# A change to a kernel

A Trainium2 kernel in raw Bass. Each change is traced through the code before it is run; then its result is given, and at the end why.

## The inputs

From the reference program:

~~~python
D_MODEL = 1024
BATCH = 1
SEQ = 512
DEPTH = 1
SSD_EXPAND = 2
D_INNER = SSD_EXPAND * D_MODEL
SSD_HEAD_DIM = 64
SSD_HEADS = D_INNER // SSD_HEAD_DIM
SSD_GROUPS = 8
SSD_STATE = 128
SSD_CONV = 5
SSD_CHUNK = 128
CONV_DIM = D_INNER + 2 * SSD_GROUPS * SSD_STATE
ATTN_HEAD_DIM = 64
ATTN_Q_HEADS = D_MODEL // ATTN_HEAD_DIM
ATTN_KV_HEADS = 4
ATTN_WIDTH = ATTN_Q_HEADS * ATTN_HEAD_DIM
KV_WIDTH = ATTN_KV_HEADS * ATTN_HEAD_DIM
WINDOW = 128
BLOCK = 128
N_BUCKETS = 32
MAX_DISTANCE = 128
D_FF = 4 * D_MODEL
EPS = 1e-6
IN_SPLITS = (D_INNER, CONV_DIM, 2 * SSD_HEADS, ATTN_WIDTH, KV_WIDTH, KV_WIDTH, 2 * D_MODEL)
N_IN = sum(IN_SPLITS)
DEPTH_2 = 2
N_A_LAYERS = DEPTH_2 // 2
N_B_LAYERS = DEPTH_2 - N_A_LAYERS
CHUNK = 128
A_WIDTH = 2 * D_MODEL
A_GROUPS = 8
A_GROUP_CH = A_WIDTH // A_GROUPS
HEAD_DIM = 64
N_Q_HEADS = D_MODEL // HEAD_DIM
N_KV_HEADS = 4
Q_PER_KV = N_Q_HEADS // N_KV_HEADS
B_WIDTH = N_Q_HEADS * HEAD_DIM
KV_WIDTH_2 = N_KV_HEADS * HEAD_DIM
def setup_inputs(seed=0):
    out = dict(first_inputs(seed))
    for name, value in second_inputs(seed + 1).items():
        if name != "x":
            out[name + "_2"] = value
    return out
def setup_inputs(seed=0):
    import zlib
    import numpy as np
    out = dict(_drawn_inputs(seed))
    spreads = {}
    factors = {'attn_sink': 8.0, 'a_ln_g_2': 3.626, 'a_ln_b_2': 8.0}
    for name, (base, spread) in spreads.items():
        noise = np.random.default_rng([zlib.crc32(name.encode()), seed]).standard_normal(out[name].shape)
        drawn = base * np.exp(spread * noise) if base else spread * noise
        out[name] = __import__('jax').numpy.asarray(drawn.astype(out[name].dtype))
    for name, factor in factors.items():
        out[name] = (out[name] * factor).astype(out[name].dtype)
    return out
~~~

## The kernel

This version passes the check below. Parts that the changes do not touch are left out, as marked.

~~~python
from contextlib import ExitStack
import math
import numpy as np
import concourse.bass as bass
from concourse import mybir
F32 = mybir.dt.float32
FR = mybir.dt.float32r
ALU = mybir.AluOpType
ACT = mybir.ActivationFunctionType
AX = mybir.AxisListType
P = 128
TOK = 512
NT = TOK // P
DM = 1024
KT = DM // P
NCOL = 512
DI = 2048
G = 8
R = 4
HP = 64
GW = R * HP
NH = G * R
NQ = 16
# ... lines 24 to 32 stand in the diff
                  ("conv_w", 160), ("conv_b", 32), ("d_skip", 32), ("a_log", 64), ("dt_bias", 64),
                  ("sink1", 16), ("sink2", 16), ("b_s", 8), ("b_gate", 16)):
    PC[_name] = _n
# ... lines 36 to 39 left out
class Chain:
    def __init__(self, eng, sem):
        self.eng, self.sem, self.n, self.i, self.n0, self.per = eng, sem, 0, None, 0, 0
# ... lines 43 to 47 left out
    def count(self, ins):
# ... lines 49 to 58 left out
def two_blocks(nc, d, out):
    ctx = ExitStack()
    with ctx:
        map_start = (nc.sbuf_base + 31) // 32 * 32
        def at(name, offset, shape, dt=F32):
            return nc.alloc_sbuf_tensor_at(name, shape, dt, offset=map_start + offset)
        def sem(name):
            return ctx.enter_context(nc.semaphore(name))
        KB = 1024
        A0, B0, W0, RAW0, X0, R0, C0 = 0, 32 * KB, 96 * KB, 128 * KB, 144 * KB, 160 * KB, 198 * KB
        a_hi = at("a_hi", A0, [P, KT, TOK], FR)
        a_lo = at("a_lo", A0 + 16 * KB, [P, KT, TOK], FR)
        w_hi = at("w_hi", W0, [P, KT, NCOL], FR)
        w_lo = at("w_lo", W0 + 16 * KB, [P, KT, NCOL], FR)
        raw = at("raw", RAW0, [P, KT, NCOL])
        x_res = at("x_res", X0, [P, NT, DM])
# ... lines 75 to 89 left out
        def col(name, i, n=1):
            return par[:, PC[name] + i:PC[name] + i + n]
# ... lines 92 to 137 left out
        dist = at("dist", B0, [P, 256])
# ... lines 139 to 149 left out
        o2 = at("o2", B0 + 32 * KB, [P, NT, DM])
        b_hi = at("b_hi", B0, [P, KT, TOK], FR)
        b_lo = at("b_lo", B0 + 16 * KB, [P, KT, TOK], FR)
# ... lines 153 to 163 stand in the diff
        sz2 = at("sz2", R0 + 8 * KB, [P, NT, NCOL])
        ln_g = at("ln_g", R0 + 16 * KB, [P, DI])
        ln_b = at("ln_b", R0 + 24 * KB, [P, DI])
        wsT = at("wsT", R0 + 32 * KB, [P, G, P])
        junk2 = at("junk2", B0, [P, DI])
        ws_cur = at("ws_cur", R0 + 36 * KB, [P, 2, P])
        class Spare:
            def __init__(self, name, hi, lo):
                self.tiles_hi = [at(f"{name}_hi{k}", o, [P, NCOL], FR) for k, o in enumerate(hi)]
                self.tiles_lo = [at(f"{name}_lo{k}", o, [P, NCOL], FR) for k, o in enumerate(lo)]
            def hi(self, k):
                return self.tiles_hi[k][:, :]
            def lo(self, k):
# ... lines 177 to 187 stand in the diff
        step_done = sem("step_done")
        bank_full = sem("bank_full")
# ... lines 190 to 200 stand in the diff
            if k % 2 == 0:
                eng.wait_ge(raw_landed[k // 2], (p + 1) * 16)
            if not first:
                eng.wait_ge(step_done, (p - 1) * 8 + k + 1)
            eng.activation(w_hi[:, k, :], raw[:, k, :], ACT.Copy).then_inc(hi_done, 1)
        def make_lo(eng, p, k):
            eng.wait_ge(hi_done, p * 8 + k + 1)
            eng.tensor_tensor(w_lo[:, k, :], raw[:, k, :], w_hi[:, k, :].bitcast(F32),
                              ALU.subtract).then_inc(lo_done, 1)
        def spare_hi(eng, spare, p, k):
            if k % 2 == 0:
                eng.wait_ge(raw_landed[k // 2], (p + 1) * 16)
            eng.activation(spare.hi(k), raw[:, k, :], ACT.Copy).then_inc(hi_done, 1)
        def spare_lo(eng, spare, p, k):
            eng.wait_ge(hi_done, p * 8 + k + 1)
# ... lines 216 to 223 left out
        def main_step(eng, p, k, act_hi, act_lo, feature_major, og, first=True, last=True, free_wait=True,
                      before=None, after=None):
            eng.wait_ge(lo_done, p * 8 + k + 1)
            for m in range(4):
# ... lines 228 to 236 left out
                for n, (lhs, rhs) in enumerate(passes):
                    mm = eng.matmul(mb[m][:, :], lhs, rhs, start=(first and k == 0 and n == 0),
# ... lines 239 to 245 left out
        def part_step(eng, p, k, act_hi, act_lo, feature_major, og, part, first=True, last=True, spare=None):
            eng.wait_ge(lo_done, p * 8 + k + 1)
            wh = w_hi[:, k, :] if spare is None else spare.hi(k)
            wl = w_lo[:, k, :] if spare is None else spare.lo(k)
            t = slice(part[0] * P, part[-1] * P + P)
            end = part[-1] == NT - 1
            for m in range(4) if feature_major else part:
# ... lines 253 to 261 left out
                for n, (lhs, rhs) in enumerate(passes):
                    mm = eng.matmul(out, lhs, rhs, start=(first and k == 0 and n == 0), stop=(last and k == KT - 1 and n == 2))
# ... lines 264 to 268 left out
        def wait_full(eng, p, og, m):
            if m < 3:
                eng.wait_ge(bank_full, og * 3 + m + 1)
            else:
                eng.wait_ge(step_done, p * 8 + 8)
# ... lines 274 to 317 left out
            def at(self, i):
                return i % KT, slice(i // KT * 2 * P, i // KT * 2 * P + 2 * P)
# ... lines 320 to 343 left out
        norm_sq, norm_ms, norm_rs, norm_xn = sem("norm_sq"), sem("norm_ms"), sem("norm_rs"), sem("norm_xn")
# ... lines 345 to 390 left out
            def load_gain(self, eng):
                eng.dma_start(g_row[:, :], row_bcast(d[self.gain_row], 0, DM)).then_inc(res_gain, 16)
            def dve_take(self, eng, n, add=False, og=None, p=None, ms=range(NT)):
                og = self.og + n if og is None else og
                p = self.p + (n + 1) * self.np - 1 if p is None else p
                for m in ms:
                    wait_full(eng, p, og, m)
                    f = self.fb[:, m, n * NCOL:(n + 1) * NCOL]
                    if add:
                        eng.tensor_tensor(f, f, mb[m][:, :], ALU.add).then_inc(bank_free, 1)
                    else:
                        eng.tensor_copy(f, mb[m][:, :]).then_inc(bank_free, 1)
            def act_sq(self, eng, n, og=None, ms=range(NT)):
                og = self.og + n if og is None else og
                for m in ms:
                    i = n * NT + m
                    eng.wait_ge(bank_free, og * 4 + m + 1)
                    if i:
                        eng.wait_ge(res_sq, self.i * 2 * NT + i)
                    eng.activation(junk_q[:, :], self.fb[:, m, n * NCOL:(n + 1) * NCOL], ACT.Square,
                                   accum_out=small[:, self.s + i:self.s + i + 1]).then_inc(res_sq, 1)
# ... lines 412 to 443 left out
            def wait_new(self, eng, m):
                eng.wait_ge(res_new, self.i * NT + m + 1)
# ... lines 446 to 450 left out
        turned = sem("turned")
# ... lines 452 to 532 left out
        class Attention:
# ... lines 534 to 578 left out
            def dve_take_q(self, eng, j, ms):
                for m in ms:
                    for half in range(2):
                        rows, other = slice(half * HP, half * HP + HP), slice(HP - half * HP, 2 * HP - half * HP)
                        eng.wait_ge(q_hi, j * 8 + (self.b * 8 + 2 * m + half + 1))
                        lo = eng.scalar_tensor_tensor(self.q_hl[half][other, m, :], mb[m][rows, :], self.q_scale(j, half * 4 + m),
# ... lines 585 to 759 left out
        res1 = Residual(0, P_WO, O_WO, "post_mix", 4, 1)
        norm1 = RowNorm(1, None, junk, 12)
        op1 = HalfOperand("op1", x_res, [to_a(lambda k: col("pre_mlp", k))])
        res2 = Residual(1, 0, 0, "post_mlp", 4, 2)
        norm2 = RowNorm(2, None, junk, 12)
# ... lines 765 to 891 left out
            def add(m):
                if m < 3:
                    res.dve_wait_gain(dve, m)
                res.dve_add_one(dve, m)
                res.wait_new(dve, m)
# ... lines 897 to 943 left out
        f_act, f_sq, f_ready = sem("f_act"), sem("f_sq"), sem("f_ready")
        half_set = sem("half_set")
        ln_landed, ws_landed, ws_masked = sem("ln_landed"), sem("ws_landed"), sem("ws_masked")
# ... lines 947 to 952 left out
        def ao(k):
# ... lines 954 to 958 left out
        def y_dst(j, k, part):
            if not isinstance(j, int):
                return (b_hi, b_lo)[part][:, bass.ds(j * 4 + k, 1), :].rearrange("p o t -> p (o t)")
            return y2[:, k, part, :] if j == 2 else (a_hi, a_lo)[part][:, 4 + k, :]
        def y23(k):
            return (y_dst(2, k, 0), y_dst(2, k, 1)) if k < 4 else ao(k)
# ... lines 965 to 970 stand in the diff
            for m in range(NT):
                sp.wait_ge(x_landed[m], 16)
            for q in range(4):
# ... lines 974 to 983 stand in the diff
            sp.wait_ge(stored, 16 * NT)
        @block.gpsimd
        def _(pool):
# ... lines 987 to 996 left out
            pool.tensor_tensor(wdt[:, :, 1, :], wdt_raw[:, :, :], wdt[:, :, 0, :].bitcast(F32), ALU.subtract).then_inc(dt_w_lo, 1)
# ... lines 998 to 1036 left out
            norm_group(pool, 4)
            norm_group(pool, 5)
            with pool.Fori(P_SSD + 1, P_MLP) as p:
# ... lines 1040 to 1046 stand in the diff
            with pool.Fori(P_V + 1, P_UZ + 1) as p:
                for k in range(KT):
                    make_lo(pool, p, k)
# ... lines 1050 to 1062 left out
        def _(act):
            ch = Chain(act, act_chain)
            def hi(p, ks=range(KT), first=False):
                for k in ks:
                    make_hi(act, p, k, first)
            def load(dst, src, signal):
                act.dma_start(dst, src).then_inc(signal, 16)
# ... lines 1070 to 1271 left out
            for n in range(2):
# ... lines 1273 to 1281 left out
                for m in range(4):
                    act.wait_ge(bank_free, 4 * (O_GA + n) + m + 1)
                    act.activation(ga[:, 4 * n + m, :], ga[:, 4 * n + m, :], ACT.Tanh, scale=0.5).then_inc(ga_tanh, 1)
            def mix_round(k):
                act.wait_ge(ao_mul, k + 1)
                act.activation(a_hi[:, k, :], mix_t[:, k, :], ACT.Copy, scale=0.5).then_inc(mix_hi, 1)
# ... lines 1288 to 1293 left out
                mix_round(k)
            res1.load_gain(act)
# ... lines 1296 to 1335 stand in the diff
            for k in range(7):
                if k >= 1 and k <= NT:
# ... lines 1338 to 1342 left out
            def take_u(j):
                for m in range(4):
                    wait_full(act, j * 2 + P_UZ, j * 2 + O_UZ, m)
                    act.wait_ge(sp_y, one_up(j * 4))
                    act.activation(gu[:, m, :], mb[m][:, :], ACT.Gelu_apprx_tanh, scale=norm2.root(m)).then_inc(bank_free, 1)
            def take_z(j):
                for m in range(4):
                    wait_full(act, j * 2 + (P_UZ + 1), j * 2 + (O_UZ + 1), m)
# ... lines 1351 to 1411 left out
        def _(pe):
            def panel(p, og, operand, feature_major, ready=None, first=True, last=True, free_wait=True, aux=None, k_off=0):
                for k in range(KT):
                    if ready is not None:
                        pe.wait_ge(*ready(k))
                    h, l = operand(k + k_off)
                    main_step(pe, p, k, h, l, feature_major, og, first, last, free_wait)
                    if aux is not None:
                        aux(k)
            def tail_panel(p, og, operand, first=True, k_off=0, turn=None):
                for m in range(NT):
                    for k in range(KT):
                        h, l = operand(k + k_off)
                        part_step(pe, p, k, h, l, False, og, (m,), first, True)
                        if turn is not None and m == 3 and k >= 6:
                            op, norm = turn
                            for i in (2 * k - 12, 2 * k - 11):
                                op.pe(pe, i, norm)
            def head_panel(op, norm, p, og, operand, feature_major, spare, root_of=None):
                for i in range(2 * KT):
                    pe.wait_ge(op.ready, i * len(op.outs) + 1)
                    h, l = operand(i % KT)
                    part_step(pe, p, i % KT, h, l, feature_major, og, HALVES[i // KT], spare=spare)
                    if i + 4 < 2 * KT:
                        op.pe(pe, i + 4, norm)
                    if i == 14 and root_of is not None:
                        pe.wait_ge(norm_rs, root_of.i * NT + NT)
                        for m in range(NT):
                            row = pe.matmul(ab[0][:, m * P:(m + 1) * P], root_of.root(m).broadcast_to((P, P)), ident, start=True, stop=True)
                        row.then_inc(root_turned, 1)
# ... lines 1442 to 1540 left out
            for n in range(2):
                for kp in range(2):
# ... lines 1543 to 1547 left out
                    panel(P_SSD + 2 * n + kp, O_SSD + n, fo, True, ready=lambda k, kp=kp: (op_y.ready, 8 * kp + k + 1),
                          first=(kp == 0), last=(kp == 1), k_off=8 * kp, aux=under)
            def query_panel(p, og, operand, after, second=None, last_head=None):
# ... lines 1551 to 1558 left out
                for m in range(4):
                    for k in range(4, KT):
# ... lines 1561 to 1563 left out
                        for n, (lhs, rhs) in enumerate(((w_hi[:, k, c], h), (w_hi[:, k, c], l), (w_lo[:, k, c], h))):
                            mm = pe.matmul(mb[m][:, :], lhs, rhs, start=False, stop=(k == KT - 1 and n == 2))
# ... lines 1566 to 1597 left out
            pe.wait_ge(att_out, one_up(NQ))
            panel(P_GA + 1, O_GA + 1, ao, True, aux=lambda k: op_o1.pe(pe, [2 * k, 2 * k + 1]) if k < 4 else None)
            panel(P_AO, O_AO, bo, True, ready=lambda k: (op_o1.ready, k + 1))
# ... lines 1601 to 1621 stand in the diff
            def gmlp_under(j):
                def aux(k):
# ... lines 1624 to 1648 left out
            for n in range(2):
                for kp in range(2):
# ... lines 1651 to 1653 left out
                    panel(P_A2O + 2 * n + kp, O_A2O + n, y23 if kp else bo, False, first=(kp == 0), last=(kp == 1),
                          ready=(lambda k, kp=kp: (yt_ready, one_up(8 * kp + k + 1))), aux=gmlp_under(3) if (n, kp) == (0, 0) else None)
# ... lines 1656 to 1684 left out
        def _(dve):
# ... lines 1686 to 1724 left out
            def conv(g, taken, pair):
# ... lines 1726 to 1730 left out
                for k in (0, 1, 3, 4):
                    s = k - 2
                    o0, o1_, i0 = max(0, -s), TOK - max(0, s), max(0, s)
                    for m in two:
                        ch.wait(0 if k == 4 and m == two[1] else 1)
                        acc = u_acc[:, m, o0:o1_]
                        ins = dve.scalar_tensor_tensor(acc, u_raw[:, m, i0:i0 + o1_ - o0], tap(m, k), acc, ALU.mult, ALU.add)
# ... lines 1738 to 1768 left out
            def ssd_group(gp, half):
# ... lines 1770 to 1787 left out
                def take_off(i):
                    bank = (i + 1) % 2
                    dve.wait_ge(off_full, g * 3 + (i + 1))
                    for n in (2 * i, 2 * i + 1):
# ... lines 1792 to 1794 left out
                        ins = dve.tensor_tensor(off_t[:, n % 2, :].rearrange("p (r q) -> p r q", r=R), b, ec, ALU.mult)
# ... lines 1796 to 1820 left out
                for t2 in range(2):
# ... lines 1822 to 1825 left out
                    ins = dve.tensor_tensor(y2, y2, ab[t2][:, :].rearrange("p (c n) -> p c n", c=2), ALU.add)
# ... lines 1827 to 1884 left out
            for n in range(2):
                for m in range(NT):
# ... lines 1887 to 1890 left out
                    dve.scalar_tensor_tensor(gt[:, m, :], ga[:, 4 * n + m, :], 1.0, mb[m][:, :], ALU.add, ALU.mult).then_inc(bank_free, 1)
                for m in range(NT):
                    k = 4 * n + m
                    dve.wait_ge(bank_free, 4 * (O_AO + n) + m + 1)
                    dve.tensor_tensor(mix_t[:, k, :], mix_t[:, k, :], gt[:, m, :], ALU.add).then_inc(ao_mul, 1)
                for k in range(4 * n, 4 * n + 4):
                    dve.wait_ge(mix_hi, k + 1)
                    dve.scalar_tensor_tensor(a_lo[:, k, :], mix_t[:, k, :], 0.5, a_hi[:, k, :].bitcast(F32),
                                             ALU.mult, ALU.subtract).then_inc(mix_ready, 1)
            res1.dve_take(dve, 0)
            res1.dve_gain(dve, ch, 0)
# ... lines 1902 to 1926 stand in the diff
            ch(dve.tensor_tensor(s4[2], s4[2], s4[3], ALU.add))
            ch(dve.tensor_tensor(s4[0], s4[0], s4[2], ALU.add))
# ... lines 1929 to 1934 left out
            def v_norm_cols(c0):
                c = bass.ds(c0, NCOL)
                for m in range(NT):
                    part = vv[:, m, c]
                    ch.count(dve.scalar_tensor_tensor(part, part, small[:, 16 + m:17 + m], ln_g[:, c], ALU.add, ALU.mult))
                for m in range(NT):
                    ch.wait(NT - 1 - m)
                    part = vv[:, m, c]
# ... lines 1943 to 2006 left out
def shape_constants():
# ... lines 2008 to 2013 left out
    dd = P + i[:, None] - np.arange(256)[None, :]
    dist = np.where((dd >= 0) & (dd < P), dd, 1e33).astype(np.float32)
    return c, dist
def weight_stream(w):
    win = w["w_in"][0]
    panels = []
    def add(m, rows=0):
        m = m[rows:rows + DM]
        panels.append(m.reshape(4, 2, P, NCOL).transpose(0, 2, 1, 3).reshape(4, P, 2 * NCOL))
# ... lines 2023 to 2025 left out
    def col(m, i, n=NCOL):
        return m[:, i:i + n]
# ... lines 2028 to 2038 left out
        for kp in range(2):
            add(col(w["w_ssd_out"][0], n * NCOL), kp * DM)
    for j in range(2):
        add(q_cols(win[:, 6208:7232], j))
        add(col(win, 7744 + j * NCOL))
    for n in range(2):
        add(col(win, 8768 + n * NCOL))
# ... lines 2046 to 2057 stand in the diff
    for j in range(4):
        add(col(a_in, j * NCOL))
        add(col(a_in, 4096 + j * NCOL))
    for n in range(2):
        for kp in range(2):
            add(col(w["a_w_out_2"][0], n * NCOL), kp * DM)
    add(np.concatenate([w["w_k_2"], w["w_v_2"]], axis=1))
    b_in = w["b_w_in_2"][0]
    for j in range(2):
        add(q_cols(b_in[:, 0:1024], j))
# ... lines 2068 to 2075 stand in the diff
        par[:, PC[name]:PC[name] + v.shape[1]] = v
    for name, key in (("pre_mix", "pre_mix_norm"), ("pre_mlp", "pre_mlp_norm"), ("a_pre", "a_pre_g_2"), ("b_pre", "b_pre_g_2"), ("ssd_norm", "ssd_norm")):
        put(name, w[key][0].reshape(-1, P).T)
    put("kv_norm", w["kv_norm_g_2"].reshape(-1, P).T)
    tiles = [[2 * g, 2 * g + 1, 16 + g, 24 + g] for g in range(G)]
    order = np.array(tiles).ravel()
    cw = w["conv_w"][0, :, 0].reshape(5, 32, P)[:, order]
    put("conv_w", cw.transpose(2, 1, 0).reshape(P, 160))
    put("conv_b", w["conv_b"][0].reshape(32, P)[order].T)
    for name, v in (("d_skip", w["d_skip"][0]), ("a_log", w["a_log"][0].ravel()), ("dt_bias", w["dt_bias"][0].ravel()),
                    ("sink1", w["attn_sink"][0]), ("sink2", w["b_sinks_2"][0])):
        put(name, np.broadcast_to(v, (P, v.size)))
    put("b_s", w["a_b_s_2"][0].T)
    put("b_gate", w["b_gate"][0].reshape(16, P).T)
    return par
def kernel(**inputs):
    import concourse.bacc as _bacc
    from concourse.bass_utils import run_bass_kernel_spmd as _run
# ... lines 2094 to 2100 stand in the diff
        "a_post": w["a_post_g_2"][0], "b_post": w["b_post_g_2"][0], "ln_g": w["a_ln_g_2"][0], "ln_b": w["a_ln_b_2"][0],
        "w_s_t": w["a_w_s_2"][0].transpose(2, 0, 1).reshape(P, G * P),
    }
# ... lines 2104 to 2110 left out
~~~

## The check

Each version is built for the chip and then run in the instruction-level simulator with its race detector on. The run must end, and the outputs must be finite and agree with the reference within bounds. A version can fail by a data race, a semaphore race, a deadlock, NaN or inf, wrong values, a read of memory that it has not written, or a refusal by the build. The simulator fills memory that was never written with NaN and refuses most reads of bytes that still belong to an earlier tile.

## Change 1, to the kernel above

~~~diff
--- before.py
+++ after.py
@@ -24,9 +24,13 @@
 EPS = 1e-6
 NEG = -1.0e30
 P_X0, P_Z, P_KV, P_SSD, P_QG, P_GA, P_AO, P_WO = 0, 2, 12, 13, 17, 21, 23, 25
-P_MLP, P_V, P_UZ, P_A2O, P_KV2, P_QZ, P_BO, NPAN = 27, 43, 47, 55, 59, 60, 64, 66
+P_MLP, P_V, P_UZ, P_A2O, P_KV2, P_QZ, P_BO, NPAN = 27, 49, 53, 61, 65, 66, 70, 72
+P_IN = (27, 28, 29, 34, 35, 40, 41, 46)
+P_PAIR = (30, 36, 42)
+P_OUT = 47
+NSTREAM = 60
 O_X0, O_Z, O_KV, O_SSD, O_QG, O_GA, O_AO, O_WO = 0, 2, 12, 13, 15, 19, 21, 23
-O_MLP, O_V, O_UZ, O_A2O, O_KV2, O_QZ, O_BO = 25, 37, 41, 49, 51, 52, 56
+O_MLP, O_V, O_UZ, O_A2O, O_KV2, O_QZ, O_BO = 25, 35, 39, 47, 49, 50, 54
 PC = {}
 _n = 0
 for _name, _w in (("pre_mix", 8), ("pre_mlp", 8), ("a_pre", 8), ("kv_norm", 8), ("b_pre", 8), ("ssd_norm", 16),
@@ -153,11 +157,17 @@
         fb = at("fb", R0, [P, NT, DM])
         g_row = at("g_row", R0 + 16 * KB, [P, DM])
         junk = at("junk", R0 + 20 * KB, [P, DM])
-        relu = at("relu", R0 + 24 * KB, [P, 4, TOK])
         root_row = at("root_row", R0 + 36 * KB, [P, TOK])
         junk_q = at("junk_q", R0 + 24 * KB, [P, NCOL])
         f_hi = at("f_hi", B0, [P, 16, TOK], FR)
         f_lo = at("f_lo", B0 + 32 * KB, [P, 16, TOK], FR)
+        f_even = at("f_even", B0 + 32 * KB, [P, 4, TOK])
+        f_odd = at("f_odd", R0 + 24 * KB, [P, 4, TOK])
+        set1 = [at("set1_hi", B0, [P, 4, TOK], FR), at("set1_lo", B0 + 8 * KB, [P, 4, TOK], FR)]
+        set2 = [at("set2_hi", B0 + 16 * KB, [P, 4, TOK], FR), at("set2_lo", B0 + 24 * KB, [P, 4, TOK], FR)]
+        set3 = [at("set3_hi", B0 + 40 * KB, [P, 4, TOK], FR), at("set3_lo", B0 + 48 * KB, [P, 4, TOK], FR)]
+        set4 = [at("set4_hi", B0 + 56 * KB, [P, 4, 2 * P], FR), at("set4_lo", B0 + 60 * KB, [P, 4, 2 * P], FR)]
+        raw_x = at("raw_x", X0, [P, KT, NCOL])
         vv = at("vv", B0 + 32 * KB, [P, NT, DI])
         y2 = at("y2", B0 + 32 * KB, [P, NT, 4, TOK], FR)
         gu = at("gu", R0, [P, NT, NCOL])
@@ -177,11 +187,13 @@
                 return self.tiles_lo[k][:, :] if k < len(self.tiles_lo) else w_lo[:, k, :]
         NSP = 6
         spare1 = Spare("spare1", [B0 + (16 + 2 * k) * KB for k in range(KT)], [B0 + (48 + 2 * k) * KB for k in range(NSP)])
-        spare2 = Spare("spare2", [B0 + 2 * k * KB for k in range(KT)], [B0 + o * KB for o in (34, 36, 38, 42, 44, 46)])
+        spare2 = Spare("spare2", [B0 + o * KB for o in (34, 36, 38, 42, 44, 46, 50, 52)],
+                       [B0 + o * KB for o in (54, 58, 60, 62)] + [R0 + o * KB for o in (32, 34)])
         spare3 = Spare("spare3", [B0 + o * KB for o in (36, 38, 44, 46, 52, 54, 60, 62)], [R0 + (26 + 2 * k) * KB for k in range(NSP)])
         mb = [ctx.enter_context(nc.psum_tensor(f"main{m}", [P, 512], F32)) for m in range(4)]
         ab = [ctx.enter_context(nc.psum_tensor(f"aux{m}", [P, 512], F32)) for m in range(4)]
         rel_dram = nc.dram_tensor("rel_rows", (NQ, P * TOK), F32, kind="Internal").ap()
+        x_dram = nc.dram_tensor("x_rows", (NT, P, DM), F32, kind="Internal").ap()
         raw_landed = [sem(f"raw_landed{q}") for q in range(4)]
         hi_done = sem("hi_done")
         lo_done = sem("lo_done")
@@ -190,11 +202,11 @@
         bank_free = sem("bank_free")
         def one_up(count):
             return count + 1
-        def load_quarter(eng, p, q):
+        def load_quarter(eng, p, q, skipped=0):
             if isinstance(p, int):
-                src = d["w_stream"][p, q]
+                src = d["w_stream"][p - skipped, q]
             else:
-                src = d["w_stream"][bass.ds(p, 1), q].rearrange("o p n -> p (o n)")
+                src = d["w_stream"][bass.ds(p - skipped, 1), q].rearrange("o p n -> p (o n)")
             eng.dma_start(raw[:, 2 * q:2 * q + 2, :].rearrange("p k n -> p (k n)"), src) \
                .then_inc(raw_landed[q], 16)
         def make_hi(eng, p, k, first=False):
@@ -965,6 +977,35 @@
         def rel_bias(j):
             v = rel_dram[bass.ds(j * 8, 8), :]
             return bass.AP(rel_dram.tensor, v.offset + 127, [[TOK - 1, P], [P * TOK, 8], [1, 384]])
+        pair_landed = [sem(f"pair_landed{i}") for i in range(8)]
+        pair_sum = sem("pair_sum")
+        pair_full, pair_taken = sem("pair_full"), sem("pair_taken")
+        s3_done, s2_done, s1_done, s4_done = sem("s3_done"), sem("s2_done"), sem("s1_done"), sem("s4_done")
+        set_hi = [sem(f"set{n}_split") for n in range(1, 5)]
+        set_ready = [sem(f"set{n}_ready") for n in range(1, 5)]
+        x_kept, x_back = sem("x_kept"), sem("x_back")
+        FROM_A, FROM_C, FROM_B, FROM_D = 0, 4, 8, 12
+        PAIR_SRC = (FROM_A, FROM_C, FROM_A, FROM_A, FROM_B, FROM_D, FROM_C)
+        SUM3, SUM2, SUM4, SUM1 = 0, 2, 4, 6
+        PAIR_SUM = (None, None, SUM2, SUM1, SUM3, None, SUM4)
+        BANK_X, BANK_Y, BANK_Z = (ab[0], ab[1]), (mb[0], mb[1]), (ab[2], ab[3])
+        def pair_tile(j, kk, n=1):
+            i = PAIR_SRC[j] + kk
+            return raw_x[:, i:i + n, :] if i < 8 else raw[:, i - 8:i - 8 + n, :]
+        def pair_hi(eng, c, t):
+            base, j, kk = 8 * P_PAIR[c], t // 4, t % 4
+            if kk % 2 == 0:
+                if PAIR_SUM[j] is None:
+                    eng.wait_ge(pair_landed[PAIR_SRC[j] // 2 + kk // 2], 16 * (c + 1))
+                else:
+                    eng.wait_ge(pair_sum, 8 * c + PAIR_SUM[j] + kk // 2 + 1)
+            eng.wait_ge(step_done, base + t - 7)
+            eng.activation(w_hi[:, t % 8, :], pair_tile(j, kk)[:, 0, :], ACT.Copy).then_inc(hi_done, 5 if t == 27 else 1)
+        def pair_lo(eng, c, t):
+            base = 8 * P_PAIR[c]
+            eng.wait_ge(hi_done, base + t + 1)
+            eng.tensor_tensor(w_lo[:, t % 8, :], pair_tile(t // 4, t % 4)[:, 0, :], w_hi[:, t % 8, :].bitcast(F32),
+                              ALU.subtract).then_inc(lo_done, 5 if t == 27 else 1)
         block = ctx.enter_context(nc.Block())
         @block.sync
         def _(sp):
@@ -974,10 +1015,51 @@
                 load_quarter(sp, 0, q)
             for semaphore in (logits, biased, values, exp_done, den_done, p_in, att_out, f_ready, sp_y, yt_turned, yt_ready, z_gate, sp_full):
                 sp.sem_inc(semaphore, 1)
-            with sp.Fori(1, NPAN) as p:
+            with sp.Fori(1, P_IN[2] + 1) as p:
                 for q in range(4):
                     sp.wait_ge(lo_done, (p - 1) * 8 + 2 * q + 2)
                     load_quarter(sp, p, q)
+            def load_pair(c, i):
+                to = raw_x[:, 2 * i:2 * i + 2, :] if i < 4 else raw[:, 2 * i - 8:2 * i - 6, :]
+                sp.dma_start(to.rearrange("p k n -> p (k n)"), d["w_pairs"][c, i]).then_inc(pair_landed[i], 16)
+            def load_x(m):
+                sp.dma_start(x_res[:, m, :], x_dram[m]).then_inc(x_back, 16)
+            sp.wait_ge(op1.turned, 2 * KT)
+            sp.wait_ge(norm_sq, 2 * NT)
+            for m in range(NT):
+                res1.wait_new(sp, m)
+                sp.dma_start(x_dram[m], x_res[:, m, :]).then_inc(x_kept, 16)
+            sp.wait_ge(x_kept, 16 * NT)
+            for i in range(4):
+                load_pair(0, i)
+            for c in range(3):
+                base, p = 8 * P_PAIR[c], P_IN[2 * c + 3]
+                for q in range(4):
+                    sp.wait_ge(lo_done, base - 8 + 2 * q + 2)
+                    load_pair(c, 4 + q)
+                def x_slot(i):
+                    if c < 2:
+                        load_pair(c + 1, i)
+                    else:
+                        load_x(i)
+                for i in range(2):
+                    sp.wait_ge(lo_done, base + 14 + 2 * i)
+                    x_slot(i)
+                for q in range(4):
+                    sp.wait_ge(lo_done, base + 18 + 2 * q)
+                    sp.sem_inc(raw_landed[q], 64)
+                    load_quarter(sp, p, q, 4 * c + 4)
+                for i in range(2, 4):
+                    sp.wait_ge(lo_done, base + 22 + 2 * i)
+                    x_slot(i)
+                if c < 2:
+                    for q in range(4):
+                        sp.wait_ge(lo_done, p * 8 + 2 * q + 2)
+                        load_quarter(sp, p + 1, q, 4 * c + 4)
+            with sp.Fori(P_OUT, NPAN) as p:
+                for q in range(4):
+                    sp.wait_ge(lo_done, (p - 1) * 8 + 2 * q + 2)
+                    load_quarter(sp, p, q, 12)
             for m in range(NT):
                 res4.wait_new(sp, m)
                 sp.dma_start(out[0, m * P:(m + 1) * P, :], x_res[:, m, :]).then_inc(stored, 16)
@@ -1040,7 +1122,13 @@
                 for k in range(KT):
                     make_lo(pool, p, k)
             pool_turn_late(pool, res1, norm1, P_MLP, spare1)
-            with pool.Fori(P_MLP + 1, P_V) as p:
+            for c in range(3):
+                for p in (P_IN[2 * c + 1], P_IN[2 * c + 2]):
+                    for k in range(KT):
+                        make_lo(pool, p, k)
+                for t in range(28):
+                    pair_lo(pool, c, t)
+            with pool.Fori(P_IN[7], P_V) as p:
                 for k in range(KT):
                     make_lo(pool, p, k)
             pool_turn_late(pool, res2, norm2, P_V, spare2)
@@ -1296,40 +1384,96 @@
             hi(P_WO + 1)
             res1.act_sq(act, 0)
             act_turn_bank(act, res1, norm1, op1, P_WO + 2, spare1, O_WO + 1)
-            for h in range(2):
-                base, ob = P_MLP + 8 * h, O_MLP + 6 * h
-                hi(base + 1, range(7) if h else [6])
-                with act.Fori(0, 4) as i:
-                    make_hi(act, i + (base + 1), 7)
-                    for m in range(4):
-                        act.wait_ge(f_sq, i * 4 + (16 * h + m + 1))
-                        act.activation(f_hi[:, bass.ds(i * 4 + m, 1), :].rearrange("p o t -> p (o t)"), relu[:, m, :], ACT.Copy).then_inc(f_act, 1)
-                    for k in range(7):
-                        make_hi(act, i + (base + 2), k)
-                hi(base + 5, [7])
-                hi(base + 6)
-                hi(base + 7)
-                if h == 1:
-                    res1.wait_new(act, NT - 1)
-                    res2.load_gain(act)
-                    res2.act_sq(act, 0, O_MLP + 10)
-                if h == 0:
-                    hi(base + 8)
+            def square(n, m):
+                f = (f_even, f_odd)[n % 2][:, m, :]
+                act.wait_ge(bank_free, 4 * (O_MLP + n) + m + 1)
+                act.activation(f, f, ACT.Square).then_inc(f_sq, 1)
+            def split1(c, kk):
+                act.wait_ge(s3_done, 4 * c + kk + 1)
+                if c:
+                    act.wait_ge(step_done, 8 * P_PAIR[c - 1] + 20)
+                act.activation(set1[0][:, kk, :], f_even[:, kk, :], ACT.Copy).then_inc(set_hi[0], 1)
+            def split2(c, kk):
+                act.wait_ge(f_sq, 8 * c + 4 + kk + 1)
+                if c:
+                    act.wait_ge(step_done, 8 * P_PAIR[c - 1] + 32)
+                act.activation(set2[0][:, kk, :], f_odd[:, kk, :], ACT.Copy).then_inc(set_hi[1], 1)
+            def split3(c, kk):
+                act.wait_ge(s1_done, 4 * c + kk + 1)
+                if c:
+                    act.wait_ge(step_done, 8 * P_PAIR[c - 1] + 16)
+                act.activation(set3[0][:, kk, :], f_even[:, kk, :], ACT.Copy).then_inc(set_hi[2], 1)
+            def split4(c, kk):
+                act.wait_ge(s4_done, 4 * c + kk + 1)
+                if c:
+                    act.wait_ge(step_done, 8 * P_PAIR[c - 1] + 24)
+                act.activation(set4[0][:, kk, :], f_odd[:, kk, 0:2 * P], ACT.Copy).then_inc(set_hi[3], 1)
+            def split_out(n, kk):
+                act.wait_ge(f_sq, 4 * n + kk + 1)
+                act.wait_ge(step_done, 8 * P_PAIR[2] + (20 if n == 6 else 32))
+                f, s_hi = ((f_even, set1), (f_odd, set2))[n - 6]
+                act.activation(s_hi[0][:, kk, :], f[:, kk, :], ACT.Copy).then_inc(f_act, 1)
+            hi(P_IN[1], [6, 7])
+            for m in range(4):
+                square(0, m)
+            for k in range(7):
+                hi(P_IN[2], [k])
+                if k < 4:
+                    split1(0, k)
+            for c in range(3):
+                hi(P_IN[2 * c + 2], [7])
+                for m in range(4):
+                    square(2 * c + 1, m)
+                for kk in range(4):
+                    split2(c, kk)
+                pair_hi(act, c, 0)
+                split3(c, 0)
+                split3(c, 1)
+                pair_hi(act, c, 1)
+                split3(c, 2)
+                split3(c, 3)
+                pair_hi(act, c, 2)
+                for kk in range(4):
+                    pair_hi(act, c, 3 + kk)
+                    split4(c, kk)
+                pair_hi(act, c, 7)
+                for m in range(4):
+                    pair_hi(act, c, 8 + m)
+                    square(2 * c + 2, m)
+                for t in range(12, 28):
+                    pair_hi(act, c, t)
+                for kk in range(4):
+                    if c < 2:
+                        split1(c + 1, kk)
+                    else:
+                        split_out(6, kk)
+                hi(P_IN[2 * c + 3])
+                hi(P_IN[2 * c + 3] + 1, range(7))
+            hi(P_OUT, [7])
+            for m in range(4):
+                square(7, m)
+            for kk in range(4):
+                split_out(7, kk)
+            hi(P_OUT + 1)
+            res1.wait_new(act, NT - 1)
+            res2.load_gain(act)
+            res2.act_sq(act, 0, O_MLP + 8)
             def take_v(n, m):
                 wait_full(act, P_V + n, O_V + n, m)
                 act.activation(vv[:, m, n * NCOL:(n + 1) * NCOL], mb[m][:, :], ACT.Gelu_apprx_tanh, scale=norm2.root(m),
                                accum_out=small[:, 64 + n * 4 + m:65 + n * 4 + m]).then_inc(bank_free, 1)
-            act_turn_late(act, res2, norm2, op2, P_MLP + 16, spare2, O_MLP + 11, lambda m: take_v(0, m))
+            act_turn_late(act, res2, norm2, op2, P_V, spare2, O_MLP + 9, lambda m: take_v(0, m))
             act.wait_ge(op2.turned, 2 * KT)
             act.wait_ge(norm_sq, 3 * NT)
             load(ln_g[:, :], row_bcast(d["ln_g"], 0, DI), ln_landed)
             load(ln_b[:, :], row_bcast(d["ln_b"], 0, DI), ln_landed)
-            load(wsT[:, :, :].rearrange("p g t -> p (g t)"), d["w_s_t"], ws_landed)
             hi(P_V + 1, [6])
             norm2.act_wait_root(act, 2)
             for n in range(4):
                 for m in range(4) if n else (2, 3):
                     take_v(n, m)
+                if n == 0:
+                    load(wsT[:, :, :].rearrange("p g t -> p (g t)"), d["w_s_t"], ws_landed)
                 hi(P_V + n + 1, [7])
                 if n < 3:
                     hi(P_V + n + 2, range(7))
@@ -1601,21 +1745,46 @@
             panel(P_AO + 1, O_AO + 1, bo, True)
             panel(P_WO, O_WO, ao, False, ready=lambda k: (mix_ready, k + 1))
             tail_panel(P_WO + 1, O_WO + 1, ao, turn=(op1, res1))
-            for h in range(2):
-                base, ob = P_MLP + 8 * h, O_MLP + 6 * h
-                if h == 0:
-                    head_panel(op1, res1, base, ob, ao, True, spare1, root_of=norm1)
-                else:
-                    panel(base, ob, ao, True)
-                with pe.Fori(1, 4) as i:
-                    panel(i + base, i + ob, ao, True)
-                for n in range(2):
-                    for kp in range(2):
-                        if (h, n, kp) == (1, 1, 1):
-                            tail_panel(base + 7, ob + 5, fo, first=False, k_off=8, turn=(op2, res2))
-                            break
-                        panel(base + 4 + 2 * n + kp, ob + 4 + n, fo, False, first=(kp == 0), last=(kp == 1), k_off=8 * kp,
-                              ready=(lambda k, h=h, kp=kp: (f_ready, one_up(16 * h + 8 * kp + k + 1))))
+            def pair_product(c, j, part, rows, banks, taken, begin=False):
+                base = 8 * P_PAIR[c]
+                for kk in range(4):
+                    t = 4 * j + kk
+                    pe.wait_ge(lo_done, base + t + 1)
+                    pe.wait_ge(set_ready[part - 1], 4 * c + kk + 1)
+                    if kk == 0 and taken > 0:
+                        pe.wait_ge(pair_taken, taken)
+                    s_hi, s_lo = (set1, set2, set3, set4)[part - 1]
+                    wh, wl = w_hi[:, t % 8, :], w_lo[:, t % 8, :]
+                    for q in range(2):
+                        if j == 1 and kk == 0:
+                            pe.wait_ge(bank_free, 4 * (O_MLP + 2 * c + 2) + q + 1)
+                        at_q = slice(rows * 2 * P + q * P, rows * 2 * P + q * P + P)
+                        for n, (lhs, rhs) in enumerate(((s_hi[:, kk, at_q], wh), (s_hi[:, kk, at_q], wl), (s_lo[:, kk, at_q], wh))):
+                            mm = pe.matmul(banks[q][:, :], lhs, rhs, start=(begin and kk == 0 and n == 0), stop=(kk == 3 and n == 2),
+                                           skip_group_check=not begin)
+                        if q == 0 and kk == 3:
+                            mm.then_inc(pair_full, 1)
+                    mm.then_inc(step_done, 5 if t == 27 else 1)
+            def pair_chunk(c):
+                pair_product(c, 0, 1, 0, BANK_X, 14 * c, True)
+                pair_product(c, 1, 2, 0, BANK_Y, 14 * c - 10, True)
+                pair_product(c, 2, 3, 1, BANK_X, 14 * c + 2)
+                pair_product(c, 3, 3, 0, BANK_Z, 14 * c - 2, True)
+                pair_product(c, 4, 1, 1, BANK_X, 14 * c + 6)
+                pair_product(c, 5, 4, 0, BANK_Z, 14 * c + 8)
+                pair_product(c, 6, 2, 1, BANK_X, 14 * c + 10)
+            def fm(k):
+                s_hi, s_lo = set1 if k < 4 else set2
+                return s_hi[:, k % 4, :], s_lo[:, k % 4, :]
+            head_panel(op1, res1, P_IN[0], O_MLP, ao, True, spare1, root_of=norm1)
+            for c in range(3):
+                panel(P_IN[2 * c + 1], O_MLP + 2 * c + 1, ao, True)
+                panel(P_IN[2 * c + 2], O_MLP + 2 * c + 2, ao, True)
+                pair_chunk(c)
+            panel(P_IN[7], O_MLP + 7, ao, True)
+            panel(P_OUT, O_MLP + 8, fm, False, ready=lambda k: (f_ready, one_up(k + 1)))
+            pe.wait_ge(pair_taken, 42)
+            tail_panel(P_OUT + 1, O_MLP + 9, fm, turn=(op2, res2))
             head_panel(op2, res2, P_V, O_V, ao, False, spare2)
             with pe.Fori(1, 5) as n:
                 panel(n + P_V, n + O_V, ao, False)
@@ -1902,25 +2071,122 @@
             dve.wait_ge(x_again, 16 * NT)
             dve_turn_bank(dve, ch, res1, norm1, op1, O_WO + 1, P_WO + 1)
             dve.wait_ge(root_set, 1)
-            for h in range(2):
-                base, ob = P_MLP + 8 * h, O_MLP + 6 * h
-                with dve.Fori(0, 4) as i:
-                    for m in range(4):
-                        wait_full(dve, i + base, i + ob, m)
-                        dve.wait_ge(f_ready, one_up(i * 4 + 16 * h))
-                        dve.scalar_tensor_tensor(relu[:, m, :], mb[m][:, :], 0.0, root_row[:, :], ALU.max, ALU.mult).then_inc(bank_free, 1)
-                    for m in range(4):
-                        dve.wait_ge(bank_free, i * 4 + (4 * ob + m + 1))
-                        dve.tensor_tensor(relu[:, m, :], relu[:, m, :], relu[:, m, :], ALU.mult).then_inc(f_sq, 1)
-                    for m in range(4):
-                        dve.wait_ge(f_act, i * 4 + (16 * h + m + 1))
-                        tile = bass.ds(i * 4 + m, 1)
-                        dve.tensor_tensor(f_lo[:, tile, :].rearrange("p o t -> p (o t)"), relu[:, m, :],
-                                          f_hi[:, tile, :].rearrange("p o t -> p (o t)").bitcast(F32), ALU.subtract).then_inc(f_ready, 1)
-                for n in range(2 - h):
-                    res2.dve_take(dve, n, add=(h == 1), og=ob + 4 + n, p=base + 5 + 2 * n)
+            def relu_row(n, f):
+                for m in range(4):
+                    wait_full(dve, P_IN[n], O_MLP + n, m)
+                    dve.scalar_tensor_tensor(f[:, m, :], mb[m][:, :], 0.0, root_row[:, :], ALU.max, ALU.mult).then_inc(bank_free, 1)
+            def set_lo(part, count, kk, f):
+                dve.wait_ge(set_hi[part - 1], count)
+                s_hi, s_lo = (set1, set2, set3, set4)[part - 1]
+                dve.tensor_tensor(s_lo[:, kk, :], f, s_hi[:, kk, :].bitcast(F32), ALU.subtract).then_inc(set_ready[part - 1], 1)
+            left, right = slice(0, 2 * P), slice(2 * P, 4 * P)
+            def sum3(c, kk):
+                dve.wait_ge(f_sq, 8 * c + kk + 1)
+                dve.tensor_tensor(f_even[:, kk, right], f_even[:, kk, left], f_even[:, kk, right], ALU.subtract).then_inc(s3_done, 1)
+            def sum2(c, kk):
+                dve.wait_ge(f_sq, 8 * c + 4 + kk + 1)
+                dve.wait_ge(set_ready[0], 4 * c + kk + 1)
+                dve.tensor_tensor(f_even[:, kk, right], f_odd[:, kk, right], f_even[:, kk, right], ALU.subtract).then_inc(s2_done, 1)
+            def sum1(c, kk):
+                dve.wait_ge(s2_done, 4 * c + kk + 1)
+                dve.tensor_tensor(f_even[:, kk, left], f_even[:, kk, right], f_even[:, kk, left], ALU.add).then_inc(s1_done, 1)
+            def sum4(c, kk):
+                dve.wait_ge(set_ready[1], 4 * c + kk + 1)
+                dve.tensor_tensor(f_odd[:, kk, left], f_odd[:, kk, left], f_even[:, kk, right], ALU.subtract).then_inc(s4_done, 1)
+            def w_sum3(c, h):
+                dve.wait_ge(pair_landed[4 + h], 16 * (c + 1))
+                dve.wait_ge(pair_landed[6 + h], 16 * (c + 1))
+                b, dd = raw[:, 2 * h:2 * h + 2, :], raw[:, 4 + 2 * h:6 + 2 * h, :]
+                dve.tensor_tensor(b, dd, b, ALU.subtract).then_inc(pair_sum, 1)
+            def w_sum2(c, h):
+                dve.wait_ge(pair_sum, 8 * c + SUM3 + h + 1)
+                dve.wait_ge(lo_done, 8 * P_PAIR[c] + 2 * h + 2)
+                a = raw_x[:, 2 * h:2 * h + 2, :]
+                dve.tensor_tensor(a, a, raw[:, 2 * h:2 * h + 2, :], ALU.add).then_inc(pair_sum, 1)
+            def w_sum4(c, h):
+                dve.wait_ge(pair_sum, 8 * c + SUM2 + h + 1)
+                dve.wait_ge(lo_done, 8 * P_PAIR[c] + 4 + 2 * h + 2)
+                cc = raw_x[:, 4 + 2 * h:6 + 2 * h, :]
+                dve.tensor_tensor(cc, cc, raw_x[:, 2 * h:2 * h + 2, :], ALU.subtract).then_inc(pair_sum, 1)
+            def w_sum1(c, h):
+                dve.wait_ge(pair_sum, 8 * c + SUM4 + h + 1)
+                dve.wait_ge(lo_done, 8 * P_PAIR[c] + 8 + 2 * h + 2)
+                a = raw_x[:, 2 * h:2 * h + 2, :]
+                dve.tensor_tensor(a, raw[:, 4 + 2 * h:6 + 2 * h, :], a, ALU.subtract).then_inc(pair_sum, 1)
+            def take_product(c, j, banks, half, n, add):
+                if c or j:
+                    dve.wait_ge(pair_taken, 14 * c + 2 * j)
+                for q in range(2):
+                    if q == 0:
+                        dve.wait_ge(pair_full, 7 * c + j + 1)
+                    else:
+                        dve.wait_ge(step_done, 8 * P_PAIR[c] + 4 * j + 4)
+                    f = fb[:, 2 * half + q, n * NCOL:(n + 1) * NCOL]
+                    if add:
+                        dve.tensor_tensor(f, f, banks[q][:, :], ALU.add).then_inc(pair_taken, 1)
+                    else:
+                        dve.tensor_copy(f, banks[q][:, :]).then_inc(pair_taken, 1)
+            def out_lo(n, kk):
+                dve.wait_ge(f_act, 4 * (n - 6) + kk + 1)
+                f, s = ((f_even, set1), (f_odd, set2))[n - 6]
+                dve.tensor_tensor(s[1][:, kk, :], f[:, kk, :], s[0][:, kk, :].bitcast(F32), ALU.subtract).then_inc(f_ready, 1)
+            relu_row(0, f_even)
+            for kk in range(4):
+                sum3(0, kk)
+            for kk in range(4):
+                set_lo(1, kk + 1, kk, f_even[:, kk, :])
+            for c in range(3):
+                if c:
+                    dve.wait_ge(set_ready[3], 4 * c)
+                relu_row(2 * c + 1, f_odd)
+                for kk in range(4):
+                    sum2(c, kk)
+                    sum1(c, kk)
+                for kk in range(4):
+                    set_lo(2, 4 * c + kk + 1, kk, f_odd[:, kk, :])
+                w_sum3(c, 0)
+                w_sum3(c, 1)
+                w_sum2(c, 0)
+                for kk in range(2):
+                    set_lo(3, 4 * c + kk + 1, kk, f_even[:, kk, :])
+                w_sum2(c, 1)
+                for kk in range(2, 4):
+                    set_lo(3, 4 * c + kk + 1, kk, f_even[:, kk, :])
+                for kk in range(4):
+                    sum4(c, kk)
+                for kk in range(4):
+                    set_lo(4, 4 * c + kk + 1, kk, f_odd[:, kk, left])
+                w_sum4(c, 0)
+                dve.wait_ge(s4_done, 4 * c + 4)
+                dve.wait_ge(set_ready[2], 4 * c + 4)
+                relu_row(2 * c + 2, f_even)
+                w_sum4(c, 1)
+                take_product(c, 0, BANK_X, 0, 0, c > 0)
+                w_sum1(c, 0)
+                w_sum1(c, 1)
+                if c < 2:
+                    for kk in range(4):
+                        sum3(c + 1, kk)
+                take_product(c, 1, BANK_Y, 0, 0, True)
+                take_product(c, 2, BANK_X, 0, 1, c > 0)
+                take_product(c, 3, BANK_Z, 1, 1, c > 0)
+                take_product(c, 4, BANK_X, 1, 1, True)
+                for kk in range(4):
+                    if c < 2:
+                        set_lo(1, 4 * c + 4 + kk + 1, kk, f_even[:, kk, :])
+                    else:
+                        out_lo(6, kk)
+                take_product(c, 5, BANK_Z, 0, 1, True)
+                take_product(c, 6, BANK_X, 1, 0, c > 0)
+            dve.wait_ge(set_ready[3], 12)
+            relu_row(7, f_odd)
+            for kk in range(4):
+                out_lo(7, kk)
+            dve.wait_ge(pair_taken, 42)
+            res2.dve_take(dve, 0, add=True, og=O_MLP + 8, p=P_OUT)
+            dve.wait_ge(x_back, 16 * NT)
             res2.dve_gain(dve, ch, 0)
-            dve_turn_late(dve, ch, res2, norm2, op2, O_MLP + 11, P_MLP + 15)
+            dve_turn_late(dve, ch, res2, norm2, op2, O_MLP + 9, P_OUT + 1)
             dve.wait_ge(bank_free, 4 * (O_V + 4))
             s4 = [small[:, 64 + 4 * n:68 + 4 * n] for n in range(4)]
             ch(dve.tensor_tensor(s4[0], s4[0], s4[1], ALU.add))
@@ -2046,12 +2312,10 @@
     for name in ("w_attn_out", "w_o"):
         for n in range(2):
             add(col(w[name][0], n * NCOL))
-    for h in range(2):
-        for i in range(4):
-            add(col(w["w_mlp_in"][0], (4 * h + i) * NCOL))
-        for n in range(2):
-            for kp in range(2):
-                add(col(w["w_mlp_out"][0], n * NCOL), h * 2048 + kp * DM)
+    for i in range(8):
+        add(col(w["w_mlp_in"][0], i * NCOL))
+    for n in range(2):
+        add(col(w["w_mlp_out"][0], n * NCOL), 3 * DM)
     a_in = w["a_w_in_2"][0]
     for n in range(4):
         add(col(a_in, 2048 + n * NCOL))
@@ -2068,8 +2332,12 @@
         add(col(b_in, 1024 + j * NCOL))
     for n in range(2):
         add(col(w["b_w_out_2"][0], n * NCOL))
-    assert len(panels) == NPAN
+    assert len(panels) == NSTREAM
     return np.stack(panels)
+def pair_stream(m):
+    blocks = [m[r:r + NCOL, n:n + NCOL].reshape(2, 2, P, NCOL).transpose(0, 2, 1, 3).reshape(2, P, 2 * NCOL)
+              for n in (0, NCOL) for r in (0, NCOL)]
+    return np.concatenate(blocks)
 def packed_params(w):
     par = np.zeros((P, NPAR), np.float32)
     def put(name, v):
@@ -2094,7 +2362,7 @@
     w = {k: np.asarray(v) for k, v in inputs.items()}
     consts, dist = shape_constants()
     arrays = {
-        "x": w["x"], "w_stream": weight_stream(w), "params": packed_params(w), "consts": consts, "dist": dist,
+        "x": w["x"], "w_stream": weight_stream(w), "w_pairs": np.stack([pair_stream(w["w_mlp_out"][0][c * DM:(c + 1) * DM]) for c in range(3)]), "params": packed_params(w), "consts": consts, "dist": dist,
         "w_dt": w["w_in"][0][:, 6144:6208].reshape(KT, P, 64).transpose(1, 0, 2).reshape(P, KT * 64),
         "rel_bias_table": w["rel_bias_table"], "rel_onehot": rel_onehot(),
         "post_mix": w["post_mix_norm"][0], "post_mlp": w["post_mlp_norm"][0],
~~~

### Trace

1. The hunks in order.
 - Constants: panel numbers stretch. `P_IN`=27,28,29,34,35,40,41,46; `P_PAIR`=30,36,42; `P_OUT`=47; `NPAN`=72, `NSTREAM`=60.
 - Tiles: `relu` goes. `f_even`, `f_odd`, four split sets and `raw_x` (over `x_res`) arrive; `spare2` moves; `x_dram` is new.
 - `load_quarter` gets `skipped`.
 - Semaphores, pair tables, `pair_hi`, `pair_lo`.
 - SP: saves `x_res`, loads pair weights, restores `x_res`.
 - Pool: low parts of panels and pairs.
 - ACT: squares, splits; the `wsT` load moves later.
 - PE: seven products per chunk into `ab[0..3]`, `mb[0..1]`.
 - DVE: sums, takes into `fb`.
 - Host: stream of 60 panels, `w_pairs`.

2. Algebra. `pair_stream` orders the blocks B11, B21, B12, B22, which are A, C, B, D with tile bases 0, 4, 8, 12.
 - DVE weights: B becomes B22-B12 (T3). A becomes B11+T3 (T2). C becomes B21-T2 (-T4). A then becomes B22-T2 (T1).
 - Activations: `sum3` gives S3=A11-A21, `sum2` gives A22-S3=S2, `sum1` gives S2+A11=S1, `sum4` gives A12-S2=S4.
 - Products: X=A11·B11; Y=A12·B21; X+=S2·T2; Z=S1·T1; X+=S3·T3; Z+=S4·B22; X-=A22·T4.
 - Takes: C11=X0+Y; C12=X after j=2, plus the final Z; C22=Z after j=3, plus X after j=4; C21=the final X. This is the correct Winograd form.
 - For c=0 the copies (`add` false) are j=0,2,3,6. They hit four distinct quarters of `fb`, each before any add to that quarter.

3. Panel counters. Do 28 steps fill four panel numbers? `t==27` adds 5, so 27+5=32 on `hi_done`, `lo_done` and `step_done`. Panel 34 at k=0 waits 33*8+1=265=base+25, which is t=24, the last user of slot 0. At k=3 it waits base+28, met by t=27's 5. At t=0 `pair_hi` waits base-7=233, panel 29's step 0. The slots agree.

4. `raw_landed`. After panel 29 it is 480. `sem_inc(raw_landed[q], 64)` makes 544 and the DMA makes 560=35*16, the value panel 34 waits for. Could the increment satisfy an open wait? SP does it after `lo_done` base+18+2q, so ACT's wait of 480 is already past, and the new DMA is issued after the increment. Stream indices: 34-4=30, 40-8=32, 46-12=34, 71-12=59. They are contiguous and the last is in range.

5. `x_res` under `raw_x`. SP waits `op1.turned` 16, `norm_sq` 8 and all four `res1.wait_new`, stores, then waits `x_kept` 64 before loading pair 0. In chunk 2 `load_x(m)` fills 4 KiB, tiles 2m and 2m+1, after `lo_done` base+14, +16, +26, +28: the last reads of A (t=12..15) and C (t=24..27). DVE waits `x_back` 64 before `dve_gain`. Each DMA semaphore is awaited at its full total, as the Trainium skill's DMA page asks.

6. Pair weights overwritten in place.
 - `w_sum2` waits `lo_done` base+2h+2, so t=0..3 have read A. `w_sum4` waits base+6 or +8, so C is read. `w_sum1` waits base+10 or +12, so T2 is read.
 - `pair_sum` on DVE runs 1,2 (T3), 3,4 (T2), 5,6 (T4), 7,8 (T1), matching the table 0,2,4,6.
 - Raw quarters are refilled at base+18..24, after t=16..23. `w_sum1`'s reads of D's two halves precede t=12 and t=14 through `pair_sum` 7 and 8.

7. PSUM. X starts with `start` only at j=0. Later products have `start` false, so bits set by j=0 make them add, which is the accumulation the skill's PSUM page states; it also allows a synchronised mid-group read.
 - j=2 waits `pair_taken` 14c+2, j=4 14c+6, j=5 14c+8, j=6 14c+10, so DVE has read before PE writes. `take_product` at q=0 uses `pair_full`, at q=1 `step_done`, so reader and writer are in different banks.
 - Y is mb[0..1]: j=1 waits `bank_free` for q of the previous output. Does panel 34 write mb[0] before Y is taken? PE passed `pair_taken` 14c+6 at j=4, which includes Y's two takes.
 - For c=0, ab readers are ordered by `op.ready`, and by `root_set` through `relu_row(0)` and its `bank_free`.

8. SBUF map. Sets occupy B0+0..32 and 40..64 KiB, `f_even` 32..40, `f_odd` R0+24..32.
 - `spare1` covers B0+16..32 and 48..60. Its reads end with panel 27, before `split2` or `split3`, which follow panel 28.
 - Reuse of sets: `split1` waits base+20 (end of j=4), `split2` base+32, `split3` base+16, `split4` base+24. Each is the last product using that set.
 - `f_even` rewrite: `relu_row(2c+2)` waits `s4_done` and `set_ready[2]`. `f_odd` rewrite waits `set_ready[3]` 4c.
 - `spare2` avoids set1 and set2, which the tail reads, and avoids 32, 40, 48, 56, where `take_v(0,m)` lands. It is written only after panel 47's steps free panel 48, when `f_even`, set3 and set4 are dead: PE waited `f_ready` for `out_lo(6)`.
 - Its low tiles at R0+32 and +34 overlap `wsT`, whose load now follows `take_v(0,3)` and so panel 49's last step.
 - `junk_q` over `f_odd` is written after `dve_take`, whose panel needed `f_ready` 8.

9. DVE read-after-write on its own results. The skill's VectorE page warns that DRAIN does not protect this. `sum1` waits `s2_done`; `sum2` waits `f_sq` and `set_ready[0]`; `sum4` follows `s2_done`; takes chain on `pair_taken`; set low parts go through ACT's `set_hi`; `dve_take` waits `pair_taken` 42.

10. Deadlock, c=0. ACT's `split3(0,0)` needs `s1_done`, which through `s2_done` needs `square(1)` and `set_ready[0]`. DVE's `w_sum2(0,1)` needs t=3, which ACT issues after the `split3` calls already fed. `split4` needs `sum4`, placed after `w_sum2`; `set_lo(4)` then follows. `w_sum4(0,1)` needs t=7, whose wait is base+0, panel 29 complete.
 - `square(2,m)` needs `relu_row(2)`, which needs panel 29's banks full, set_ready and `s4_done`. `w_sum1` needs t=11, step base+4, which is j=0. `set_lo(1,5)` comes after take 4, while ACT reaches `split1(1)` after t=27, whose wait is base+20, the end of j=4. j=4 needs take 2, already issued before. No cycle.
 - c=1: `split1(2)` and `relu_row(3)` repeat this with 4c offsets. c=2: `split_out(6)` waits base+20, then `out_lo(6)`; panel 47 needs `f_ready` 8, fed by `square(7)`, `split_out(7)` and `out_lo(7)` before `hi(P_OUT + 1)`.

11. Operands and remaining doubt. lhsT is [128,128], rhs [128,512], float32r sets written by ACT Copy or DVE; set4's 256 columns fit rows=0. Each `take_product` has one PSUM input. The host counts remove 16 panels and add 10, giving 60. Increments of 5 on compute instructions remain a doubt: the skill's overview says compute semaphores step by 1, yet states no refusal of a larger step in the builder. Left-out helper bodies (`act_turn_late`, `HalfOperand`) are only partly visible; their arguments are consistent: P_V, `O_MLP + 9`, `P_OUT + 1`.

12. Weighing. No fault was established. The riskiest new access is the pair load over `x_res`, closed by `sp.wait_ge(x_kept, 16 * NT)` on the way in and `dve.wait_ge(x_back, 16 * NT)` on the way out. Residual risk lies in the increments of 5 and in the accuracy of the differenced products, which three passes should hold. The forecast is a pass.

Verdict before the run: it passes the check (chance of passing: 80 in 100).

### Result

The version passed the check. It also gave the right result on a Trainium2 chip.

## Why change 1 passed

A near version failed with a data race:

~~~text
RaceCondition: Single-core race (core 0)
WRITE(vv_164) without proper synchronization with prior op READ(spare2_hi4_191) which is PE instruction #5422, but this WRITE is only synchronized with PE instructions through #5416.
Prior Instruction I-11110 :  PE Matmult out=[dt.float32@main3_set:[[512, 128], [1, 512]]] in=[dt.float32r@spare2_hi4_191_set:[[512, 128], [1, 512]], dt.float32r@a_lo_50_set+2432:[[4096, 128], [1, 128]]] start_tensor_calc=False stop_tensor_calc=False tile_size=(128, 128) tile_position=(0, 0)  update:S[step_done]++1
[cut]
~~~

From that version to this one:

~~~diff
--- before.py
+++ after.py
@@ -188,5 +188,6 @@
         NSP = 6
         spare1 = Spare("spare1", [B0 + (16 + 2 * k) * KB for k in range(KT)], [B0 + (48 + 2 * k) * KB for k in range(NSP)])
-        spare2 = Spare("spare2", [B0 + (32 + 2 * k) * KB for k in range(KT)], [B0 + (48 + 2 * k) * KB for k in range(NSP)])
+        spare2 = Spare("spare2", [B0 + o * KB for o in (34, 36, 38, 42, 44, 46, 50, 52)],
+                       [B0 + o * KB for o in (54, 58, 60, 62)] + [R0 + o * KB for o in (32, 34)])
         spare3 = Spare("spare3", [B0 + o * KB for o in (36, 38, 44, 46, 52, 54, 60, 62)], [R0 + (26 + 2 * k) * KB for k in range(NSP)])
         mb = [ctx.enter_context(nc.psum_tensor(f"main{m}", [P, 512], F32)) for m in range(4)]
@@ -1467,5 +1468,4 @@
             load(ln_g[:, :], row_bcast(d["ln_g"], 0, DI), ln_landed)
             load(ln_b[:, :], row_bcast(d["ln_b"], 0, DI), ln_landed)
-            load(wsT[:, :, :].rearrange("p g t -> p (g t)"), d["w_s_t"], ws_landed)
             hi(P_V + 1, [6])
             norm2.act_wait_root(act, 2)
@@ -1473,4 +1473,6 @@
                 for m in range(4) if n else (2, 3):
                     take_v(n, m)
+                if n == 0:
+                    load(wsT[:, :, :].rearrange("p g t -> p (g t)"), d["w_s_t"], ws_landed)
                 hi(P_V + n + 1, [7])
                 if n < 3:
~~~

The easiest place to break was `spare2`, the weight tiles that PE reads for panel `P_V` while ACT is already writing `vv`. `vv` starts at B0+32 KiB with 8 KiB per token row m, so `take_v(0, m)` writes 2 KiB at B0+32, 40, 48 and 56. For m<3 `take_v(0, m)` waits only for bank m: `wait_full` uses `bank_full`, not the end of the panel.

In the near version the high tile k lay at B0+32+2k, so `spare2_hi4` was exactly B0+40, the bytes of `take_v(0, 1)`. The message shows this: the `vv` write is ordered with PE only through #5416, while matmult #5422, into `main3`, still reads `spare2_hi4`. The pair is likely `take_v(0, 1)` after bank 1 filled, against a later bank's matmul.

This version's line `[B0 + o * KB for o in (34, 36, 38, 42, 44, 46, 50, 52)]`, with low tiles at 54, 58, 60, 62, leaves 32, 40, 48 and 56 free. Two low tiles then move to R0+32 and R0+34, inside `wsT`, so the `wsT` load is moved behind `take_v(0, 3)`, whose `wait_full` is on `step_done` for the whole panel. The rule is the code's overlap plus the message's ordering check.

The trace in hindsight. The forecast was right. Step 8 decided it: it lists the free offsets 32, 40, 48, 56 and ties the moved `wsT` load to `take_v(0,3)`, the very fault of the near version.

Step 3 is sound in "At t=0 `pair_hi` waits base-7=233, panel 29's step 0": base is 8*30=240, and 233 is indeed panel 29's first step, so the number stands; no falsehood there. Recounted and sound: 27+5=32, 265=240+25, 480+64+16=560=35*16, stream rows 30, 32, 34 and 59.

Step 8's "`take_v(0,3)` and so panel 49's last step" agrees with `step_done` at p*8+8. 

The pass settles the open doubt of step 11 about increments of 5. The bodies of `act_turn_late` and `HalfOperand` were left out, so step 11's consistency of arguments stayed partly a guess.

To carry over. When scratch tiles share bytes with a result that is taken bank by bank, check each tile's offset against the bytes of every early take, since a wait on one bank does not show that later banks' matmuls have read their operands. When tiles move to other bytes, check also the load that fills those bytes next.
